# A change to a kernel

A Trainium2 kernel in Tile. Each change is traced through the code before it is run; then its result is given, and at the end why.

## The reference

~~~python
import numpy as np
def setup_inputs():
    B, S, D = 8, 8192, 512
    return {
        "x": np.random.randn(B, S, D).astype(np.float32),
        "lengths": np.random.randint(16, S, size=(B,)).astype(np.int64),
        "w": np.random.randn(D, D).astype(np.float32),
    }
def reference(x, lengths, w):
    B, S, D = x.shape
    pos = np.arange(S)[None, :, None]
    mask = (pos < lengths[:, None, None]).astype(np.float32)
    masked = x * mask
    cs = np.cumsum(masked, axis=1)
    midpoints = (lengths // 2).clip(0)
    b_idx = np.arange(B)
    mid_features = cs[b_idx, midpoints, :]
    return np.matmul(mid_features[:, None, :], w).squeeze(1).astype(np.float32)
import numpy as _np_drawn
_drawn = setup_inputs
def setup_inputs():
    _np_drawn.random.seed(118111574)
    return _drawn()
~~~

## The kernel

This version passes the check below.

~~~python
from contextlib import ExitStack
import concourse.bass as bass
import concourse.tile as tile
from concourse import mybir
from concourse._compat import with_exitstack
F32 = mybir.dt.float32
I32 = mybir.dt.int32
ALU = mybir.AluOpType
AX = mybir.AxisListType
P = 128
@with_exitstack
def kernel_body(
    ctx: ExitStack,
    tc: tile.TileContext,
    x: bass.AP,
    lengths: bass.AP,
    w: bass.AP,
    out: bass.AP,
):
    nc = tc.nc
    ctx.enter_context(nc.allow_non_contiguous_dma(reason="lengths"))
    ctx.enter_context(nc.allow_low_precision(reason="whole numbers below 2**24"))
    B, S, D = x.shape
    U = 4
    KC = D // P
    R = 8
    UB = S // U
    HEAD = 256
    HU = HEAD // U
    PAIRS = B // 2
    C = -(-B * (S // 2 // U + 1 - HU) // P)
    FAR = 1 << 17
    xu = x.rearrange("b (q u) d -> (b q) (u d)", u=U)
    lens_words = lengths.tensor.reshape([B]).bitcast(I32).ap().rearrange("(o t) -> o t", o=1)
    ctx.enter_context(tc.tile_critical(no_gpsimd_drain=True))
    def sb(name, shape, dt=F32):
        return ctx.enter_context(nc.sbuf_tensor(name, shape, dt))
    def ps(name, shape):
        return ctx.enter_context(nc.psum_tensor(name, shape, F32))
    def sem(name):
        return tc.alloc_semaphore(name)
    xf = sb("xf", [P, PAIRS, U * D])
    xb = sb("xb", [P, D])
    xt = sb("xt", [P, R, U * D])
    xz = sb("xz", [P, U * D])
    wt = sb("wt", [P, KC, D])
    lens = sb("lens", [1, 2 * B], I32)
    l8 = sb("l8", [1, B], I32)
    l2 = sb("l2", [1, B], I32)
    k_f = sb("k_f", [1, B])
    qe = sb("qe", [1, B])
    up_i = sb("up_i", [1, 1], I32)
    count = sb("count", [1, 1], I32)
    pad = sb("pad", [1, 1])
    row = sb("row", [1, 4 * B])
    ones = sb("ones", [1, P])
    zero = sb("zero", [1, D])
    p_i = sb("p_i", [P, 1], I32)
    p4 = sb("p4", [P, 1], I32)
    base = sb("base", [P, 1], I32)
    rank4 = sb("rank4", [P, 1])
    rank = sb("rank", [P, 1])
    q_i = sb("q_i", [P, C], I32)
    v_i = sb("v_i", [P, C * U], I32)
    f_i = sb("f_i", [P, U], I32)
    f_m = sb("f_m", [P, U], I32)
    q = sb("q", [P, C])
    v4 = sb("v4", [P, C * U])
    z = sb("z", [P, C, B + 1])
    ge = sb("ge", [P, C, B])
    idx = sb("idx", [P, C], I32)
    early = sb("early", [P, C, U, B])
    wc = sb("wc", [P, C, U, B])
    wf = sb("wf", [P, PAIRS * (U * B + 2)])
    wb = sb("wb", [P, B])
    fold_i = sb("fold_i", [P, B], I32)
    fold_m = sb("fold_m", [P, B], I32)
    fold = sb("fold", [P, B, 4])
    s_sb = sb("s_sb", [P, D])
    mf_sb = sb("mf_sb", [P, KC, 4 * B])
    o_sb = sb("o_sb", [P, P])
    s_ps = ps("s_ps", [P, D])
    mf_ps = [ps(f"mf_ps{k}", [P, D]) for k in range(KC)]
    o_ps = ps("o_ps", [P, D])
    bc_ps = ps("bc_ps", [P, D])
    s_full = [sem(f"full{c}") for c in range(C)]
    s_front = [sem(f"front{k}") for k in range(PAIRS)]
    s_back = sem("back")
    s_w = [sem(f"w{k}") for k in range(2)]
    s_len, s_out, s_pool, s_dve, s_pe, s_free, s_zero = (
        sem(n) for n in ("len", "out", "pool", "dve", "pe", "free", "zero"))
    END = "gather_end"
    LAST = slice(D - P, D)
    QUARTERS = [slice(k, D - P, KC - 1) for k in range(KC - 1)] + [LAST]
    def sync(sp):
        for b in range(B):
            skip = P if b == B - 1 else 0
            at = 64 * (b % 2)
            sp.dma_start(out=xf[at + skip // U:at + HU, b // 2],
                         in_=x[b, skip:HEAD].rearrange("(q u) d -> q (u d)", u=U),
                         ).then_inc(s_front[b // 2], 16)
        store(sp, 0)
        sp.wait_ge(s_out, 32)
    def scalar(act):
        act.dma_start(out=lens[:], in_=lens_words).then_inc(s_len, 16)
        act.memzero(xz[:])
        act.memzero(xf[64:64 + P // U, PAIRS - 1]).then_inc(s_zero, 1)
        store(act, 2)
    def store(eng, j):
        eng.wait_ge(s_dve, marks["out"])
        eng.dma_start(
            out=out.rearrange("b (j n) -> j b n", n=P)[j:j + 2],
            in_=o_sb[32 * j:32 * j + 64:4]).then_inc(s_out, 16)
    def enter(eng, name, count):
        def node(lo, hi, label):
            with nc.body(label, valid_engines=[eng.engine]):
                mid = (lo + hi) // 2
                eng.br_cmp(count, mid, target(mid + 1, hi), target(lo, mid), "IS_GT")
            for a, e in ((mid + 1, hi), (lo, mid)):
                if a < e:
                    node(a, e, target(a, e))
        def target(lo, hi):
            if lo == hi:
                return f"{name}_c{lo - 1}" if lo else f"{name}_tail"
            return f"{name}_n{lo}_{hi}"
        eng.br(target(0, C))
        node(0, C, target(0, C))
    def gpsimd(pool):
        for k in range(4):
            pool.iota(base[32 * k:32 * k + 32], pattern=[[0, 1]],
                      base=64 * (k % 2) + 8 * (k // 2) + 63 * 8 * k,
                      channel_multiplier=16).then_inc(s_pool, 1)
        pool.wait_ge(s_pool, 4)
        pool.iota(p_i[:], pattern=[[0, 1]], base=0, channel_multiplier=1)
        pool.iota(q_i[:], pattern=[[P, C]], base=0, channel_multiplier=0).then_inc(s_pool, 1)
        pool.iota(f_i[:], pattern=[[1, U]], base=0, channel_multiplier=U)
        pool.iota(fold_i[:], pattern=[[-1, B]], base=128, channel_multiplier=1)
        pool.iota(v_i[:], pattern=[[P * U, C], [1, U]], base=HEAD, channel_multiplier=0,
                  ).then_inc(s_pool, 1)
        pool.sem_inc(s_free, R)
        def gather(to, c):
            pool.indirect_dma_start(
                out=to, out_offset=None, in_=xu,
                in_offset=bass.IndirectOffsetOnAxis(ap=idx[:, c:c + 1], axis=0),
                bounds_check=B * UB - 1, oob_is_err=False,
            ).then_inc(s_full[c], 16)
        n = pool.alloc_register("n_pool")
        pool.wait_ge(s_dve, marks["count"])
        pool.load(n, count[:])
        pool.wait_ge(s_zero, 1)
        enter(pool, "gp", n)
        for c in range(C - 1, -1, -1):
            with nc.body(f"gp_c{c}", valid_engines=[pool.engine]):
                pool.wait_ge(s_dve, marks["idx"])
                if c:
                    pool.sem_inc(s_free, -1)._wait_ge(s_free, 1)
                    gather(xt[:, c % R], c)
                    pool.br(f"gp_c{c - 1}")
                else:
                    gather(xz[:], c)
                    pool.br("gp_tail")
        with nc.body("gp_tail", valid_engines=[pool.engine]):
            pool.dma_start(out=xb[:], in_=x[B - 1, :P]).then_inc(s_back, 16)
            pool.dma_start(out=wt[:, :KC - 1],
                           in_=w[:D - P].rearrange("(p k) d -> p k d", k=KC - 1)).then_inc(s_w[0], 16)
            pool.dma_start(out=wt[:, KC - 1], in_=w[LAST]).then_inc(s_w[1], 16)
            pool.drain()
            pool.br(END)
    marks = {}
    done = [0]
    def vector(dve):
        def step(do, *args, **kw):
            if done[0]:
                dve.wait_ge(s_dve, done[0])
            do(*args, **kw).then_inc(s_dve, 1)
            done[0] += 1
        def mark(name):
            marks[name] = done[0]
        tt = dve.tensor_tensor
        ts = dve.tensor_scalar
        stt = dve.scalar_tensor_tensor
        step(dve.memset, zero[:], 0.0)
        step(dve.memset, ones[:], 1.0)
        mark("ones")
        dve.wait_ge(s_pool, 5)
        step(ts, out=p4[:], in0=p_i[:], scalar1=2, scalar2=None, op0=ALU.logical_shift_right)
        step(stt, out=rank[:], in0=p4[:], scalar=-63.0, in1=base[:], op0=ALU.mult, op1=ALU.add)
        step(ts, out=q[:], in0=q_i[:], scalar1=rank[:], scalar2=None, op0=ALU.add)
        step(ts, out=z[:, :, B], in0=q[:], scalar1=float(FAR), scalar2=None, op0=ALU.add)
        dve.wait_ge(s_len, 16)
        step(ts, out=l8[:], in0=lens[:, ::2], scalar1=3, scalar2=None, op0=ALU.logical_shift_right)
        step(ts, out=k_f[:], in0=l8[:], scalar1=float(1 - HU), scalar2=0.0, op0=ALU.add, op1=ALU.max)
        step(dve.tensor_tensor_scan, out=qe[:], data0=k_f[:], data1=zero[:, :B], initial=0.0,
             op0=ALU.add, op1=ALU.add)
        step(ts, out=up_i[:], in0=qe[:, B - 1:], scalar1=float(P - 1), scalar2=None, op0=ALU.add)
        step(ts, out=count[:], in0=up_i[:], scalar1=7, scalar2=None, op0=ALU.logical_shift_right)
        mark("count")
        step(stt, out=pad[:], in0=count[:], scalar=float(P), in1=qe[:, B - 1:], op0=ALU.mult,
             op1=ALU.subtract)
        step(stt, out=row[:, :B], in0=qe[:], scalar=pad[:], in1=k_f[:], op0=ALU.add,
             op1=ALU.subtract)
        step(ts, out=row[:, B:B + 1], in0=pad[:], scalar1=-1.0, scalar2=float(HU - FAR),
             op0=ALU.mult, op1=ALU.add)
        step(ts, out=row[:, B + 1:2 * B], in0=k_f[:, :B - 1], scalar1=-1.0, scalar2=float(UB),
             op0=ALU.mult, op1=ALU.add)
        step(ts, out=l2[:], in0=lens[:, ::2], scalar1=1, scalar2=None, op0=ALU.logical_shift_right)
        step(stt, out=row[:, 2 * B:3 * B], in0=l2[:], scalar=1.0, in1=lens[:, ::2], op0=ALU.add,
             op1=ALU.min)
        step(stt, out=row[:, 3 * B:], in0=row[:, :B], scalar=float(U), in1=row[:, 2 * B:3 * B],
             op0=ALU.mult, op1=ALU.add)
        mark("row")
        dve.wait_ge(s_pe, 1)
        starts, jumps, rows, ends = (bc_ps[:, k * B:(k + 1) * B] for k in range(4))
        step(tt, out=ge[:], in0=q[:].unsqueeze(2).to_broadcast((P, C, B)),
             in1=starts.unsqueeze(1).to_broadcast((P, C, B)), op=ALU.is_ge)
        step(tt, out=z[:, :, :B], in0=ge[:], in1=jumps.unsqueeze(1).to_broadcast((P, C, B)),
             op=ALU.mult)
        step(dve.tensor_reduce, out=idx[:], in_=z[:], axis=AX.X, op=ALU.add)
        mark("idx")
        step(dve.memset, wf[:], 0.0)
        step(dve.memset, wb[:], 0.0)
        dve.wait_ge(s_pool, 6)
        step(ts, out=f_m[:], in0=f_i[:], scalar1=HEAD - 1, scalar2=None, op0=ALU.bitwise_and)
        diag = wf[:].rearrange("p (f e) -> p f e", f=PAIRS)
        for h in range(2):
            at = slice(64 * h, 64 * h + 64)
            step(tt, out=diag[at, :, h:h + U * B:B],
                 in0=f_m[at].unsqueeze(1).to_broadcast((64, PAIRS, U)),
                 in1=rows[at, h::2].unsqueeze(2).to_broadcast((64, PAIRS, U)), op=ALU.is_lt)
        mark("front")
        step(ts, out=rank4[:], in0=rank[:], scalar1=float(U), scalar2=None, op0=ALU.mult)
        step(ts, out=v4[:], in0=v_i[:], scalar1=rank4[:], scalar2=None, op0=ALU.add)
        step(tt, out=early[:].rearrange("p c u b -> p (c u) b"),
             in0=v4[:].unsqueeze(2).to_broadcast((P, C * U, B)),
             in1=ends.unsqueeze(1).to_broadcast((P, C * U, B)), op=ALU.is_lt)
        step(tt, out=wc[:], in0=early[:], in1=ge[:].unsqueeze(2).to_broadcast((P, C, U, B)),
             op=ALU.mult)
        step(ts, out=fold_m[:], in0=fold_i[:], scalar1=31, scalar2=None, op0=ALU.bitwise_and)
        step(tt, out=wb[:, B - 1:], in0=p_i[:], in1=rows[:, B - 1:], op=ALU.is_lt)
        step(dve.memset, fold[:], 0.0)
        step(ts, out=fold[:, :, 0], in0=fold_m[:], scalar1=0, scalar2=None, op0=ALU.is_equal)
        mark("w")
        dve.wait_ge(s_pe, 2)
        for k in range(KC):
            step(dve.tensor_copy, out=s_sb[:, k * P:(k + 1) * P], in_=s_ps[:, QUARTERS[k]])
        mark("s")
        for k in range(KC):
            dve.wait_ge(s_pe, 3 + k)
            step(dve.tensor_copy, out=mf_sb[:, k], in_=mf_ps[k][:, :4 * B])
        mark("mf")
        dve.wait_ge(s_pe, 3 + KC)
        step(dve.tensor_copy, out=o_sb[:], in_=o_ps[:, :P])
        mark("out")
    def tensor(pe):
        def add(j, weights, rows, cols=slice(0, D)):
            return pe.matmul(s_ps[32 * j:32 * j + B, cols], lhsT=weights, rhs=rows,
                             start=False, stop=False, skip_group_check=True,
                             tile_position=(0, 32 * j))
        n = pe.alloc_register("n_pe")
        pe.wait_ge(s_dve, marks["ones"])
        for to, width in ((s_ps, D), (o_ps, P)):
            for j in range(4):
                pe.matmul(to[32 * j:32 * j + 32, :width], lhsT=zero[:, :32], rhs=zero[:, :width],
                          start=True, stop=False, skip_group_check=True, tile_position=(0, 32 * j))
        pe.wait_ge(s_dve, marks["row"])
        pe.matmul(bc_ps[:, :4 * B], lhsT=ones[:], rhs=row[:], start=True, stop=True,
                  ).then_inc(s_pe, 1)
        pe.load(n, count[:])
        pe.wait_ge(s_dve, marks["front"])
        for f in range(PAIRS):
            pe.wait_ge(s_front[f], 32)
            if f == PAIRS - 1:
                pe.wait_ge(s_zero, 1)
            for u in range(U):
                at = (f * U + u) * B
                add(u, wf[:, at:at + B], xf[:, f, u * D:(u + 1) * D])
        pe.wait_ge(s_dve, marks["w"])
        enter(pe, "pe", n)
        for c in range(C - 1, -1, -1):
            with nc.body(f"pe_c{c}", valid_engines=[pe.engine]):
                pe.wait_ge(s_full[c], 16)
                rows = xt[:, c % R] if c else xz[:]
                for u in range(U):
                    mm = add(u, wc[:, c, u], rows[:, u * D:(u + 1) * D])
                if c:
                    mm.then_inc(s_free, 1)
                pe.br(f"pe_c{c - 1}" if c else "pe_tail")
        with nc.body("pe_tail", valid_engines=[pe.engine]):
            pe.wait_ge(s_back, 16)
            for j in range(4):
                mm = add(j, wb[:], xb[:, j * P:(j + 1) * P], slice(j * P, (j + 1) * P))
            mm.then_inc(s_pe, 1)
            for k in range(KC):
                pe.wait_ge(s_dve, marks["s"] - KC + k + 1)
                pe.matmul(mf_ps[k][:, :4 * B], lhsT=s_sb[:, k * P:(k + 1) * P],
                          rhs=fold[:].rearrange("p b r -> p (b r)"),
                          start=True, stop=True).then_inc(s_pe, 1)
            for k in range(KC):
                pe.wait_ge(s_dve, marks["mf"] - KC + k + 1)
                if k in (0, KC - 1):
                    pe.wait_ge(s_w[k // (KC - 1)], 16)
                for j in range(4):
                    mm = pe.matmul(o_ps[32 * j:32 * j + 32, :P], lhsT=mf_sb[:, k],
                                   rhs=wt[:, k, j * P:(j + 1) * P], start=False,
                                   stop=(k == KC - 1), skip_group_check=True,
                                   tile_position=(0, 32 * j))
            mm.then_inc(s_pe, 1)
            pe.br(END)
    programs = [(nc.vector, vector, "dv"), (nc.sync, sync, "sy"), (nc.scalar, scalar, "ac"),
                (nc.gpsimd, gpsimd, "gp"), (nc.tensor, tensor, "pe")]
    for eng, _, name in programs:
        eng.br(f"{name}_0")
    for eng, program, name in programs:
        with nc.body(f"{name}_0", valid_engines=[eng.engine]):
            program(eng)
            if name not in ("gp", "pe"):
                eng.br(END)
    nc.switch_bb(END)
_INS = ['x', 'lengths', 'w']
_OUTS = [((8, 512), 'float32')]
def kernel(**inputs):
    import numpy as _np
    import concourse.bacc as _bacc
    import concourse.tile as _tile
    from concourse import mybir as _mybir
    from concourse.bass_utils import run_bass_kernel_spmd as _run
    nc = _bacc.Bacc("TRN2", target_bir_lowering=False, num_devices=1)
    arrays, args = {}, []
    for name in _INS:
        a = _np.ascontiguousarray(inputs[name])
        if a.dtype.kind in "iu":
            a = a.astype(_np.int64)
        arrays[f"in_{name}_dram"] = a
        args.append(nc.dram_tensor(f"in_{name}_dram", a.shape, _mybir.dt.from_np(a.dtype), kind="ExternalInput").ap())
    for i, (shape, dtype) in enumerate(_OUTS):
        dt = _mybir.dt.from_np(_np.dtype(dtype))
        args.append(nc.dram_tensor(f"out_{i}_dram", shape, dt, kind="ExternalOutput").ap())
    with _tile.TileContext(nc) as tc:
        kernel_body(tc, *args)
    r = _run(nc, [arrays], core_ids=[0])
    got = tuple(r.results[0][f"out_{i}_dram"] for i in range(len(_OUTS)))
    return got[0]
~~~

## The check

Each version is built for the chip and then run in the instruction-level simulator with its race detector on. The run must end, and the outputs must be finite and agree with the reference within bounds. A version can fail by a data race, a semaphore race, a deadlock, NaN or inf, wrong values, a read of memory that it has not written, or a refusal by the build. The simulator fills memory that was never written with NaN and refuses most reads of bytes that still belong to an earlier tile. Tile gives a tile its slot at its first write; tiles of one tag take their slots in the order in which the code first writes them, while other ready work may be reordered; a deadlock over slots is found when the kernel is built.

## Change 1, to the kernel above

~~~diff
--- before.py
+++ after.py
@@ -62,8 +62,11 @@
     rank = sb("rank", [P, 1])
     q_i = sb("q_i", [P, C], I32)
     v_i = sb("v_i", [P, C * U], I32)
-    f_i = sb("f_i", [P, U], I32)
-    f_m = sb("f_m", [P, U], I32)
+    u_i = sb("u_i", [P, U], I32)
+    half = sb("half", [P, 1], I32)
+    odd = sb("odd", [P, 1], I32)
+    out_of = sb("out_of", [P, 1])
+    first = sb("first", [P, 2])
     q = sb("q", [P, C])
     v4 = sb("v4", [P, C * U])
     z = sb("z", [P, C, B + 1])
@@ -80,31 +83,37 @@
     mf_sb = sb("mf_sb", [P, KC, 4 * B])
     o_sb = sb("o_sb", [P, P])
     s_ps = ps("s_ps", [P, D])
-    mf_ps = [ps(f"mf_ps{k}", [P, D]) for k in range(KC)]
+    mf_ps = ps("mf_ps", [P, KC, 4 * B])
     o_ps = ps("o_ps", [P, D])
     bc_ps = ps("bc_ps", [P, D])
     s_full = [sem(f"full{c}") for c in range(C)]
     s_front = [sem(f"front{k}") for k in range(PAIRS)]
     s_back = sem("back")
-    s_w = [sem(f"w{k}") for k in range(2)]
-    s_len, s_out, s_pool, s_dve, s_pe, s_free, s_zero = (
-        sem(n) for n in ("len", "out", "pool", "dve", "pe", "free", "zero"))
+    s_w = [sem(f"w{k}") for k in range(3)]
+    s_len, s_out, s_pool, s_dve, s_pe, s_act, s_free, s_zero = (
+        sem(n) for n in ("len", "out", "pool", "dve", "pe", "act", "free", "zero"))
     END = "gather_end"
-    LAST = slice(D - P, D)
-    QUARTERS = [slice(k, D - P, KC - 1) for k in range(KC - 1)] + [LAST]
+    FIRST_HALF, LAST_HALF = slice(0, D // 2), slice(D // 2, D)
+    QUARTERS = [slice(0, D // 2, 2), slice(1, D // 2, 2), slice(2 * P, 3 * P), slice(3 * P, D)]
+    W_AT = (0, 2, 3)
     def sync(sp):
-        for b in range(B):
-            skip = P if b == B - 1 else 0
-            at = 64 * (b % 2)
-            sp.dma_start(out=xf[at + skip // U:at + HU, b // 2],
+        for f in range(PAIRS - 1):
+            sp.dma_start(out=xf[:, f],
+                         in_=x[2 * f:2 * f + 2, :HEAD].rearrange("b (q u) d -> q b (u d)", u=U),
+                         ).then_inc(s_front[f], 16)
+        sp.wait_ge(s_zero, 1)
+        for b, skip in ((B - 2, 0), (B - 1, P)):
+            sp.dma_start(out=xf[2 * skip // U + b % 2::2, PAIRS - 1],
                          in_=x[b, skip:HEAD].rearrange("(q u) d -> q (u d)", u=U),
-                         ).then_inc(s_front[b // 2], 16)
+                         ).then_inc(s_front[PAIRS - 1], 16)
         store(sp, 0)
         sp.wait_ge(s_out, 32)
     def scalar(act):
         act.dma_start(out=lens[:], in_=lens_words).then_inc(s_len, 16)
-        act.memzero(xz[:])
-        act.memzero(xf[64:64 + P // U, PAIRS - 1]).then_inc(s_zero, 1)
+        act.memzero(xf[:2 * P // U, PAIRS - 1]).then_inc(s_zero, 1)
+        act.memzero(xz[:]).then_inc(s_zero, 1)
+        act.wait_ge(s_pe, 2)
+        act.copy(out=s_sb[:, 2 * P:], in_=s_ps[:, LAST_HALF]).then_inc(s_act, 1)
         store(act, 2)
     def store(eng, j):
         eng.wait_ge(s_dve, marks["out"])
@@ -133,7 +142,7 @@
         pool.wait_ge(s_pool, 4)
         pool.iota(p_i[:], pattern=[[0, 1]], base=0, channel_multiplier=1)
         pool.iota(q_i[:], pattern=[[P, C]], base=0, channel_multiplier=0).then_inc(s_pool, 1)
-        pool.iota(f_i[:], pattern=[[1, U]], base=0, channel_multiplier=U)
+        pool.iota(u_i[:], pattern=[[1, U]], base=0, channel_multiplier=0)
         pool.iota(fold_i[:], pattern=[[-1, B]], base=128, channel_multiplier=1)
         pool.iota(v_i[:], pattern=[[P * U, C], [1, U]], base=HEAD, channel_multiplier=0,
                   ).then_inc(s_pool, 1)
@@ -147,7 +156,7 @@
         n = pool.alloc_register("n_pool")
         pool.wait_ge(s_dve, marks["count"])
         pool.load(n, count[:])
-        pool.wait_ge(s_zero, 1)
+        pool.wait_ge(s_zero, 2)
         enter(pool, "gp", n)
         for c in range(C - 1, -1, -1):
             with nc.body(f"gp_c{c}", valid_engines=[pool.engine]):
@@ -161,9 +170,10 @@
                     pool.br("gp_tail")
         with nc.body("gp_tail", valid_engines=[pool.engine]):
             pool.dma_start(out=xb[:], in_=x[B - 1, :P]).then_inc(s_back, 16)
-            pool.dma_start(out=wt[:, :KC - 1],
-                           in_=w[:D - P].rearrange("(p k) d -> p k d", k=KC - 1)).then_inc(s_w[0], 16)
-            pool.dma_start(out=wt[:, KC - 1], in_=w[LAST]).then_inc(s_w[1], 16)
+            pool.dma_start(out=wt[:, :2], in_=w[FIRST_HALF].rearrange("(p k) d -> p k d", k=2),
+                           ).then_inc(s_w[0], 16)
+            for k in (2, 3):
+                pool.dma_start(out=wt[:, k], in_=w[QUARTERS[k]]).then_inc(s_w[k - 1], 16)
             pool.drain()
             pool.br(END)
     marks = {}
@@ -220,13 +230,21 @@
         step(dve.memset, wf[:], 0.0)
         step(dve.memset, wb[:], 0.0)
         dve.wait_ge(s_pool, 6)
-        step(ts, out=f_m[:], in0=f_i[:], scalar1=HEAD - 1, scalar2=None, op0=ALU.bitwise_and)
+        step(ts, out=half[:], in0=p_i[:], scalar1=1, scalar2=None, op0=ALU.logical_shift_right)
+        step(ts, out=odd[:], in0=p_i[:], scalar1=1, scalar2=None, op0=ALU.bitwise_and)
+        step(ts, out=out_of[:], in0=odd[:], scalar1=float(-FAR), scalar2=float(FAR), op0=ALU.mult,
+             op1=ALU.add)
+        step(stt, out=first[:, 1:], in0=half[:], scalar=float(U), in1=out_of[:], op0=ALU.mult,
+             op1=ALU.add)
+        step(ts, out=out_of[:], in0=odd[:], scalar1=float(FAR), scalar2=None, op0=ALU.mult)
+        step(stt, out=first[:, :1], in0=half[:], scalar=float(U), in1=out_of[:], op0=ALU.mult,
+             op1=ALU.add)
         diag = wf[:].rearrange("p (f e) -> p f e", f=PAIRS)
         for h in range(2):
-            at = slice(64 * h, 64 * h + 64)
-            step(tt, out=diag[at, :, h:h + U * B:B],
-                 in0=f_m[at].unsqueeze(1).to_broadcast((64, PAIRS, U)),
-                 in1=rows[at, h::2].unsqueeze(2).to_broadcast((64, PAIRS, U)), op=ALU.is_lt)
+            step(stt, out=diag[:, :, h:h + U * B:B],
+                 in0=u_i[:].unsqueeze(1).to_broadcast((P, PAIRS, U)), scalar=first[:, h:h + 1],
+                 in1=rows[:, h::2].unsqueeze(2).to_broadcast((P, PAIRS, U)),
+                 op0=ALU.add, op1=ALU.is_lt)
         mark("front")
         step(ts, out=rank4[:], in0=rank[:], scalar1=float(U), scalar2=None, op0=ALU.mult)
         step(ts, out=v4[:], in0=v_i[:], scalar1=rank4[:], scalar2=None, op0=ALU.add)
@@ -241,14 +259,12 @@
         step(ts, out=fold[:, :, 0], in0=fold_m[:], scalar1=0, scalar2=None, op0=ALU.is_equal)
         mark("w")
         dve.wait_ge(s_pe, 2)
-        for k in range(KC):
-            step(dve.tensor_copy, out=s_sb[:, k * P:(k + 1) * P], in_=s_ps[:, QUARTERS[k]])
+        step(dve.tensor_copy, out=s_sb[:, :2 * P], in_=s_ps[:, FIRST_HALF])
         mark("s")
-        for k in range(KC):
-            dve.wait_ge(s_pe, 3 + k)
-            step(dve.tensor_copy, out=mf_sb[:, k], in_=mf_ps[k][:, :4 * B])
+        dve.wait_ge(s_pe, 3)
+        step(dve.tensor_copy, out=mf_sb[:], in_=mf_ps[:])
         mark("mf")
-        dve.wait_ge(s_pe, 3 + KC)
+        dve.wait_ge(s_pe, 4)
         step(dve.tensor_copy, out=o_sb[:], in_=o_ps[:, :P])
         mark("out")
     def tensor(pe):
@@ -268,9 +284,7 @@
         pe.load(n, count[:])
         pe.wait_ge(s_dve, marks["front"])
         for f in range(PAIRS):
-            pe.wait_ge(s_front[f], 32)
-            if f == PAIRS - 1:
-                pe.wait_ge(s_zero, 1)
+            pe.wait_ge(s_front[f], 32 if f == PAIRS - 1 else 16)
             for u in range(U):
                 at = (f * U + u) * B
                 add(u, wf[:, at:at + B], xf[:, f, u * D:(u + 1) * D])
@@ -290,15 +304,18 @@
             for j in range(4):
                 mm = add(j, wb[:], xb[:, j * P:(j + 1) * P], slice(j * P, (j + 1) * P))
             mm.then_inc(s_pe, 1)
+            for k, at in enumerate(QUARTERS):
+                if k == 0:
+                    pe.wait_ge(s_dve, marks["s"])
+                if k == 2:
+                    pe.wait_ge(s_act, 1)
+                mm = pe.matmul(mf_ps[:, k], lhsT=s_sb[:, at], rhs=fold[:].rearrange(
+                    "p b r -> p (b r)"), start=True, stop=True, skip_group_check=True)
+            mm.then_inc(s_pe, 1)
+            pe.wait_ge(s_dve, marks["mf"])
             for k in range(KC):
-                pe.wait_ge(s_dve, marks["s"] - KC + k + 1)
-                pe.matmul(mf_ps[k][:, :4 * B], lhsT=s_sb[:, k * P:(k + 1) * P],
-                          rhs=fold[:].rearrange("p b r -> p (b r)"),
-                          start=True, stop=True).then_inc(s_pe, 1)
-            for k in range(KC):
-                pe.wait_ge(s_dve, marks["mf"] - KC + k + 1)
-                if k in (0, KC - 1):
-                    pe.wait_ge(s_w[k // (KC - 1)], 16)
+                if k in W_AT:
+                    pe.wait_ge(s_w[W_AT.index(k)], 16)
                 for j in range(4):
                     mm = pe.matmul(o_ps[32 * j:32 * j + 32, :P], lhsT=mf_sb[:, k],
                                    rhs=wt[:, k, j * P:(j + 1) * P], start=False,
~~~

### Trace

1. The diff in order.
 - `f_i`, `f_m` give way to `u_i`, `half`, `odd`, `out_of`, `first` (SBUF).
 - `mf_ps` becomes one `[P, KC, 4*B]` PSUM tensor.
 - `s_w` gets three members, and `s_act` is new.
 - `QUARTERS` becomes two interleaved slices of columns 0..255 plus 256..383 and 384..511, with `W_AT`.
 - `sync` loads pairs interleaved by partition parity and waits on `s_zero` before pair 3.
 - `scalar` zeroes `xf[:64, 3]`, then `xz`, then copies the last half of `s_ps`.
 - `gpsimd` writes `u_i`, waits for `s_zero` 2, and loads `w` in three DMAs.
 - `vector` builds `first` and the weights by `stt`, copies the first half of `s_ps`, and makes one `mf` copy.
 - `tensor` has new front waits, four `mf` matmuls with one increment, and `W_AT` waits.

2. Loads of `xf`. For f=0, the source is `"b (q u) d -> q b (u d)"`, shape [64, 2, 2048], and the target is [128, 2048]. The flat order puts batch b, group q at partition 2q+b. The element counts agree, and the unchanged store already pairs [2, 8, 128] with [16, 128]. In pair 3, b=6 goes to partitions 0, 2, ..., 126 (64 rows from 64 groups). b=7 goes to `xf[65::2]`, 32 partitions, from rows 128..255, 32 groups. Partition 65 has q=32, row 128, which is correct. Odd partitions 1..63 hold the zeros of `memzero(xf[:64, 3])`.

3. Is the zeroing ordered before the overlapping load of b=6? ACT increments `s_zero` to 1 on the `xf` zeroing, and SP has `sp.wait_ge(s_zero, 1)`. ACT is FIFO, so value 1 can only mean the `xf` one. PE waits for 32 on `s_front[3]`, which both DMAs of that semaphore must fill, and those follow the zeroing. The removed PE wait is therefore covered. Pool waits for 2, so `xz` is zeroed before `gather(xz[:], 0)`, and PE reads `xz` only after `s_full[0]`. All of this holds.

4. Weights. For partition 5: half=2, odd=1. `first[:, 1]` = 8 + (-FAR + FAR) = 8, and `first[:, 0]` = 8 + FAR. For h=0, u+8+131072 is above every limit in `rows`, giving 0. For h=1, 8+u < rows[2f+1] is the right test for group 2. Partition 4 mirrors it. `out_of` is rewritten only after its reader, because every `step` waits on the previous `s_dve` value. `u_i` is written before the `v_i` iota that raises `s_pool` to 6, and `vector` waits for 6 first. `p_i` is covered by 5.

5. Positions. `diag` has width 34 per f, and `h:h+32:8` gives 34f+8u+h. PE reads `(f*4+u)*8` through +8, where batch 2f+h is 32f+8u+2f+h, the same address. For f=3, u=3, h=1 this is 127 against a width of 136. The `stt` has one PSUM tensor input (`rows`); `first` is a [P, 1] scalar in SBUF.

6. Projection columns. `wt[p, k]` for k=0,1 is `w[2p+k]`, and `s_sb[:, 0:256:2]`, `s_sb[:, 1:256:2]` select columns 2p+k. k=2 and k=3 are plain blocks matching `w[256:384]` and `w[384:512]`. `W_AT` maps k=0,2,3 to semaphores 0,1,2, while the loads use `s_w[0]`, `s_w[1]`, `s_w[2]`; k=1 rides on the first. No mismatch.

7. Smaller `mf_ps`: 4*32*4 = 512 bytes. Could `o_ps` share its bank if the allocation is packed? Then it would sit at bytes 2560.., and the used 512 bytes end at 3072, inside bank 1. The `start=True` matmuls of `mf_ps` would clear the bits of `o_ps`, as the Trainium skill's PSUM page states. The first `o_ps` matmul (k=0) would then overwrite and k=1..3 add, which gives the same sum. DVE reads `mf_ps` before PE goes on, by `marks["mf"]`. Either placement gives right values.

8. Counts. `s_pe`: 1 for the broadcast, 2 for the tail sum, 3 after the fourth `mf` matmul, 4 after the last `o_ps` matmul. DVE waits for 2, 3, 4. PE waits for `marks["s"]` before k=0 and for `s_act` 1 before k=2, so both halves of `s_sb` are written before being read. ACT waits for `s_pe` 2, which needs neither `s_act` nor its store. No cycle appears.

9. Evacuation of `s_ps`. ACT has `act.wait_ge(s_pe, 2)` then `act.copy(out=s_sb[:, 2 * P:], in_=s_ps[:, LAST_HALF])`. DVE has `dve.wait_ge(s_pe, 2)` then `tensor_copy(out=s_sb[:, :2 * P], in_=s_ps[:, FIRST_HALF])`. Do the two reads meet in one bank? `s_ps` is [128, 512] fp32 = 2048 bytes, exactly one bank; the halves are bytes 0..1023 and 1024..2047 of it, on all four quadrants. The SBUF targets are disjoint, but the banks are not.

10. Does anything order these reads? Both are released by the same increment of `s_pe`. ACT does not wait on `s_dve` between them, and DVE never waits on `s_act`. `s_act` is consumed only by PE. With 256 columns each, the reads run together. The Trainium skill's PSUM page states that ScalarE and VectorE reads of one bank and quadrant at once are a collision, reads against reads and disjoint columns included, and that the readers can get wrong data. The whole body is inside `tile_critical`, with semaphores set by hand, so these lines are the only ordering. The old code had DVE make all four copies of this bank, so no second engine read it.

11. Remaining places: `store` is unchanged, `s_out` still gets 32, and `fold` is complete before `marks["s"]`. The growth in SBUF is a few dozen bytes. Nothing fails there.

12. Weighing: layout, weights, semaphore counts and zeroing hold. The one fault is the pair of unordered reads of the `s_ps` bank by ACT and DVE, released together on every schedule. The data bytes do not overlap and neither access writes PSUM, so the remaining doubt is whether the detector counts read against read. The forecast is a PSUM bank conflict.

Verdict before the run: it fails with a data race (chance of passing: 39 in 100).

### Result

The version failed with a data race.

~~~text
PsumBankConflict: PSUM bank conflict (core 0): DVE READ(s_ps) and the earlier Activation READ(s_ps) both use PSUM bank 0, partitions 0-31, and nothing orders them: the earlier instruction is Activation instruction #4 and engine DVE is only synchronized with Activation instructions through #3.
Prior Instruction I-167 : ACT TensorCopy wait:S[pe]>=2 out=[dt.float32@s_sb_set+256:[[512, 128], [1, 256]]] in=[dt.float32@s_ps_set+256:[[512, 128], [1, 256]]]  update:S[act]++1
Current Instruction I-145 : DVE TensorCopy wait:S[dve]>=39 out=[dt.float32@s_sb_set:[[512, 128], [1, 256]]] in=[dt.float32@s_ps_set:[[512, 128], [1, 256]]]  update:S[dve]++1
~~~

## Trying a fix

Steps 9 and 10 found it: Activation #4 (I-167) and DVE I-145 read `s_ps` in bank 0, partitions 0-31, ordered by nothing. A repair needs disjoint quadrants or a wait; splitting at partition 64 keeps both copies concurrent, but every projection then needs `s_act`.

~~~diff
--- before.py
+++ after.py
@@ -114,5 +114,5 @@
         act.memzero(xz[:]).then_inc(s_zero, 1)
         act.wait_ge(s_pe, 2)
-        act.copy(out=s_sb[:, 2 * P:], in_=s_ps[:, LAST_HALF]).then_inc(s_act, 1)
+        act.copy(out=s_sb[64:], in_=s_ps[64:]).then_inc(s_act, 1)
         store(act, 2)
     def store(eng, j):
@@ -260,5 +260,5 @@
         mark("w")
         dve.wait_ge(s_pe, 2)
-        step(dve.tensor_copy, out=s_sb[:, :2 * P], in_=s_ps[:, FIRST_HALF])
+        step(dve.tensor_copy, out=s_sb[:64], in_=s_ps[:64])
         mark("s")
         dve.wait_ge(s_pe, 3)
@@ -308,5 +308,4 @@
                 if k == 0:
                     pe.wait_ge(s_dve, marks["s"])
-                if k == 2:
                     pe.wait_ge(s_act, 1)
                 mm = pe.matmul(mf_ps[:, k], lhsT=s_sb[:, at], rhs=fold[:].rearrange(
~~~

DVE reads quadrants 0 and 1, ACT reads quadrants 2 and 3, and together they fill all of `s_sb`. PE waits for both before k=0, whose weights now span both halves. Counts and marks stay the same. The main risk is a detector that ignores quadrants, which the partition range in the message argues against; a smaller one is a fault in the packed `mf_ps` path that the stop hid. Chance of passing: 88 in 100.

The patched version passed the check.

The run confirms in the simulator, not on a chip, that reads in separate quadrants of one bank need no order between them. The patch cures the fault and keeps both engines copying. It gives up PE's start on k=0 and k=1 before `s_act`. Another place to mend was ACT's wait: holding it until `marks["s"]` would keep the column split but not the concurrent copies. Disjoint quadrants or a wait are not the only repairs: DVE could also make both copies itself, as before the change. `LAST_HALF` is now unused.

## Why change 1 failed

The rule that decides the case is in the Trainium skill's PSUM page: two engines may not access one bank and quadrant at once, reads against reads included, while different quadrants of one bank may be read together. Before the change, DVE alone made all the copies out of `s_ps`, so no second engine read the bank.

On a chip the output would be at risk where the two reads overlap in time: the page reports `PSUM_COLLISION`, status 1004 and mostly wrong data for colliding reads. This kernel was not run on one.

The trace in hindsight. Steps 9 and 10 decided it: one 2048-byte bank, two engines released by the same `s_pe` value, nothing between them.

One side figure is wrong. Step 11 says "The growth in SBUF is a few dozen bytes". By the declared shapes, `u_i`, `half`, `odd`, `out_of` and `first` add 16+4+4+4+8 = 36 bytes per partition and `f_i`, `f_m` free 32, so the net is 4. It does not touch the verdict.

The result settles step 12's doubt: the detector does count a read against a read. The patched version keeps the parity layout, weights, zeroing order and small `mf_ps`, and it passed with them in the simulator. Step 7's packed placement stayed a supposition.

To carry over. When two of TensorE, ScalarE and VectorE access PSUM, as in an evacuation split between ScalarE and VectorE, check whether the pieces lie in different banks or quadrants. If they do not, look for semaphore waits that order the two accesses, since disjoint columns of one bank are not enough.
